# A change to a kernel

A Trainium2 kernel in raw Bass. Each change is traced through the code before it is run; then its result is given, and at the end why.

## The inputs

From the reference program:

~~~python
D_MODEL = 2048
BATCH = 1
SEQ = 256
DEPTH = 1
M_HEADS = 4
M_HEAD_DIM = 256
M_WIDTH = M_HEADS * M_HEAD_DIM
M_CHUNK = 64
M_CONV = 4
A_HEADS = 8
A_HEAD_DIM = 128
A_WIDTH = A_HEADS * A_HEAD_DIM
MOBA_BLOCK = 256
MOBA_TOPK = 3
Q_CHUNK = 16
REL_BUCKETS = 32
REL_MAX_DIST = 128
N_GROUPS = 4
EXP_PER_GROUP = 8
N_EXPERTS = N_GROUPS * EXP_PER_GROUP
TOP_K_IN_GROUP = 2
D_FF_EXPERT = 256
N_BRANCH = 2
RMS_EPS = 1e-6
LN_EPS = 1e-5
IN_COLS = 4 * M_WIDTH + 2 * M_HEADS + 3 * A_WIDTH + N_BRANCH * D_MODEL
kernel_name = 'hybrid_mlstm_moba_hmoe'
_drawn_inputs = setup_inputs
def setup_inputs(seed: int = 0) -> dict:
    key = jax.random.key(seed)
    ks = jax.random.split(key, 20)
    f32 = jnp.float32
    def nrm(k, shape, scale):
        return jax.random.normal(k, shape, f32) * scale
    i_bias = nrm(ks[4], (DEPTH, M_HEADS), 0.1)
    f_bias = jnp.linspace(3.0, 6.0, M_HEADS, dtype=f32)[None, :] + nrm(ks[5], (DEPTH, M_HEADS), 0.1)
    return {
        'x': nrm(ks[0], (BATCH, SEQ, D_MODEL), 1.0),
        'norm1_g': 1.0 + nrm(ks[1], (DEPTH, D_MODEL), 0.02),
        'w_in': nrm(ks[2], (DEPTH, D_MODEL, IN_COLS), D_MODEL ** -0.5),
        'conv_w': nrm(ks[3], (DEPTH, M_CONV, 2 * M_WIDTH), M_CONV ** -0.5),
        'if_bias': jnp.concatenate([i_bias, f_bias], axis=-1),
        'mnorm_g': 1.0 + nrm(ks[6], (DEPTH, M_WIDTH), 0.02),
        'w_branch_m': nrm(ks[7], (DEPTH, M_WIDTH, D_MODEL), M_WIDTH ** -0.5),
        'w_branch_a': nrm(ks[8], (DEPTH, A_WIDTH, D_MODEL), A_WIDTH ** -0.5),
        'w_out': nrm(ks[9], (DEPTH, D_MODEL, D_MODEL), D_MODEL ** -0.5),
        'rel_bias': nrm(ks[10], (REL_BUCKETS, A_HEADS), 0.5),
        'norm2_g': 1.0 + nrm(ks[11], (DEPTH, D_MODEL), 0.02),
        'w_grp': nrm(ks[12], (DEPTH, D_MODEL, N_GROUPS), D_MODEL ** -0.5),
        'b_grp': nrm(ks[13], (DEPTH, N_GROUPS), 0.01),
        'w_exp': nrm(ks[14], (DEPTH, D_MODEL, N_EXPERTS), D_MODEL ** -0.5),
        'b_exp': nrm(ks[15], (DEPTH, N_EXPERTS), 0.01),
        'w1': nrm(ks[16], (DEPTH, N_EXPERTS, D_MODEL, D_FF_EXPERT), D_MODEL ** -0.5),
        'w3': nrm(ks[17], (DEPTH, N_EXPERTS, D_MODEL, D_FF_EXPERT), D_MODEL ** -0.5),
        'w2': nrm(ks[18], (DEPTH, N_EXPERTS, D_FF_EXPERT, D_MODEL), D_FF_EXPERT ** -0.5),
        'final_g': 1.0 + nrm(ks[19], (D_MODEL,), 0.02),
    }
def setup_inputs(seed=0):
    import zlib
    import numpy as np
    out = dict(_drawn_inputs(seed))
    spreads = {}
    factors = {'mnorm_g': 3.285, 'b_grp': 4.928, 'b_exp': 11.581, 'final_g': 8.509, 'norm2_g': 2.76}
    for name, (base, spread) in spreads.items():
        noise = np.random.default_rng([zlib.crc32(name.encode()), seed]).standard_normal(out[name].shape)
        drawn = base * np.exp(spread * noise) if base else spread * noise
        out[name] = __import__('jax').numpy.asarray(drawn.astype(out[name].dtype))
    for name, factor in factors.items():
        out[name] = (out[name] * factor).astype(out[name].dtype)
    return out
~~~

## The kernel

This version passes the check below. Parts that the changes do not touch are left out, as marked.

~~~python
from contextlib import ExitStack, contextmanager
import numpy as np
import concourse.bass as bass
from concourse import mybir
F32 = mybir.dt.float32
F32R = mybir.dt.float32r
I32 = mybir.dt.int32
ALU = mybir.AluOpType
ACT = mybir.ActivationFunctionType
AX = mybir.AxisListType
ds = bass.ds
P = 128
T = 256
TT = T // P
D = 2048
DC = D // P
# ... lines 17 to 24 left out
FF = 256
FC = FF // P
# ... lines 27 to 34 left out
HALF_K = DC // 2
# ... lines 36 to 53 left out
SLOTS = 64
PAIRS = 2 * T
CHUNKS = T // SLOTS
GROUPS_OUT = TT * D // 512
REV = 384
G1_ROW, CONV_ROW, MN_ROW = 0, DC, DC + CONV * DC
G2_ROW = MN_ROW + M_WIDTH // P
PARAM_ROWS = G2_ROW + DC
# ... lines 62 to 72 left out
class Steps:
    def __init__(self, eng, sem):
        self.eng, self.sem, self.n, self.loops = eng, sem, 0, []
    def done(self, ins):
        ins.then_inc(self.sem, 1)
# ... lines 78 to 81 left out
        self.eng.wait_ge(self.sem, value)
# ... lines 83 to 92 left out
def layer(nc, x, norm1_g, w_in, conv_w, if_bias, mnorm_g, w_branch_m, w_branch_a, w_out, rel_bias,
          norm2_g, w_grp, b_grp, w_exp, b_exp, w1, w3, w2, final_g, onehot, out):
    ctx = ExitStack()
    with ctx:
        place = {"at": 2048, "end": 229 * 1000}
        def sb(name, shape, dt=F32, at=None):
            size = int(np.prod(shape[1:])) * 4
            where = place["at"] if at is None else at
            if at is None:
                place["at"] += (size + 31) // 32 * 32
            assert where + size <= place["end"], (name, where + size)
            return nc.alloc_sbuf_tensor_at(name, shape, dt, offset=where)
        def sem(name):
            return ctx.enter_context(nc.semaphore(name))
        KB = 1024
        AT_TOK = place["at"]
        AT_ACT = AT_TOK + 24 * KB
        AT_WRAW = AT_ACT + 32 * KB
        AT_WSPLIT = AT_WRAW + 32 * KB
        AT_GATES = AT_WSPLIT + 32 * KB
        AT_QK = AT_GATES + 32 * KB
        AT_SMALL = AT_QK + 32 * KB
        place["at"] = AT_SMALL
        tok = sb("tok", [P, 3, TT, M_WIDTH], at=AT_TOK)
        act_split = sb("act_split", [P, DC, 2, T], F32R, at=AT_ACT)
        wraw = sb("wraw", [P, RAW, HALF_K, UNIT], at=AT_WRAW)
        wsplit = sb("wsplit", [P, 2, HALF_K, 2, UNIT], F32R, at=AT_WSPLIT)
        gates = sb("gates", [P, 2 * DC, T], at=AT_GATES)
        xin = sb("xin", [P, TT, D], at=AT_GATES)
        qk = sb("qk", [P, 32, T], at=AT_QK)
        br_split = sb("br_split", [P, DC, 2, T], F32R, at=AT_QK)
        x2 = sb("x2", [P, TT, D], at=AT_TOK)
        xg = sb("xg", [P, DC, PAIRS + SLOTS], at=AT_TOK + 16 * KB)
        w13 = [sb("w13_a", [P, 2, 2, HALF_K, FF], at=AT_GATES), sb("w13_b", [P, 2, 2, HALF_K, FF], at=AT_WRAW)]
        AT_W2 = (place["end"] - 16 * KB) // 32 * 32
        w2s = [[sb("w2_a0", [P, FC, D], at=AT_GATES + 32 * KB), sb("w2_b0", [P, FC, D], at=AT_WRAW + 32 * KB)],
               [sb("w2_a1", [P, FC, D], at=AT_W2), sb("w2_b1", [P, FC, D], at=AT_WRAW + 48 * KB)]]
        x2lo = sb("x2lo", [P, TT, D], F32R, at=AT_QK)
        x2hi = sb("x2hi", [P, TT, D], F32R, at=AT_QK + 16 * KB)
        fin = sb("fin", [P, TT, D], at=AT_TOK + 16 * KB)
        fin_g = sb("fin_g", [P, D], at=AT_TOK + 32 * KB)
# ... lines 134 to 137 left out
        before = sb("before", [P, P])
# ... lines 139 to 141 left out
        g2T = sb("g2T", [P, DC])
        stat = sb("stat", [P, 64])
        power = sb("power", [P, TT])
        AT_PHASE = place["at"]
# ... lines 146 to 167 left out
        AT_EARLY = AT_CONV + 20 * KB
        param_rows = sb("param_rows", [PARAM_ROWS, P], at=AT_EARLY)
        wif_raw = sb("wif_raw", [P, DC, 2 * M_HEADS], at=AT_EARLY + 512)
        wif = sb("wif", [P, DC, 2, 2 * M_HEADS], F32R, at=AT_EARLY + 1024)
# ... lines 172 to 175 left out
        pre = sb("pre", [P, 2, T + CONV - 1], at=AT_CONV + 8 * KB)
        conv = sb("conv", [P, 2, 2, T], at=AT_CONV + 11 * KB)
        csig = sb("csig", [P, 2, T], at=AT_CONV + 16 * KB)
        diag = sb("diag", [P, TT, P], at=AT_CONV + 18 * KB)
        bsum = sb("bsum", [P, 2, 2, T], at=AT_CONV + 4 * KB)
        osum = sb("osum", [P, TT, UNIT], at=AT_CONV + 8 * KB)
        sqs = sb("sqs", [P, TT, UNIT], at=AT_CONV + 10 * KB)
        x2u = sb("x2u", [P, 2, TT, UNIT], at=AT_CONV + 12 * KB)
        x2T = sb("x2T", [P, 2, 2, T], at=AT_CONV + 16 * KB)
        xsq = sb("xsq", [P, TT, D], at=AT_QK)
        place["at"] = AT_PHASE
        wrt = sb("wrt", [P, DC, GROUPS + EXPERTS])
# ... lines 188 to 192 left out
        iota_s = sb("iota_s", [P, PAIRS])
        iota_c = sb("iota_c", [P, CHUNKS, SLOTS])
        assert place["at"] - 3 * KB - 256 < AT_CONV, "what is written while w_out streams"
# ... lines 196 to 210 left out
        sel = sb("sel", [P, TT, PAIRS], F32R)
        rms_rep = sb("rms_rep", [P, TT, P])
        assert place["at"] <= AT_W2
        slot_rms = sb("slot_rms", [P, PAIRS + SLOTS], at=AT_PHASE)
        xe = sb("xe", [P, 2, DC, SLOTS], at=AT_QK + 16 * KB)
        ys_hi = sb("ys_hi", [P, D], F32R, at=AT_QK + 24 * KB)
        ys_lo = [sb("ys_lo_left", [P, D // 2], F32R, at=AT_TOK + 52 * KB),
                 sb("ys_lo_right", [P, D // 2], F32R, at=AT_SEL)]
        place["at"] = AT_SEL + 4 * KB
        hid = sb("hid", [P, P])
        sg = sb("sg", [P, P])
# ... lines 222 to 227 stand in the diff
        ps = ctx.enter_context(nc.psum_tensor("ps", [P, 8, 512], F32))
        rev_dram = nc.dram_tensor("rev_dram", (A_HEADS, REV), F32, kind="Internal").ap()
        x_loaded = [sem("x_loaded_0"), sem("x_loaded_1")]
        par_loaded, late_loaded = sem("par_loaded"), sem("late_params_loaded")
        ident_ready, consts = sem("ident_ready"), sem("consts_ready")
        raw_loaded = [sem(f"raw_loaded{i}") for i in range(RAW)]
        rounded, split, used, acc_free = sem("rounded"), sem("split"), sem("used"), sem("acc_free")
        dve_s, pool_s = sem("dve_step"), sem("pool_step")
        squares, normed, turned, hi_ready, bank_free = (sem(n) for n in (
            "squares", "normed", "turned", "hi_ready", "bank_free"))
        param_turned, param_ready, wif_hi, wif_ready = (sem(n) for n in (
            "param_turned", "param_ready", "wif_hi", "wif_ready"))
        rev_summed, rev_ready, rev_stored, flip_loaded = (sem(n) for n in (
            "rev_summed", "rev_ready", "rev_stored", "bias_loaded"))
        conv_ready, conv_sig, first_tap, silu_done = (sem(n) for n in (
            "conv_ready", "conv_sigmoid", "first_tap", "silu_done"))
        if_products, if_copied, if_summed, absf_ready, expf_ready, onef_ready, lnf_ready, ls_ready, cum_summed, aa_ready = (
 sem(n) for n in ("if_products", "if_copied", "if_summed", "absf_ready", "expf_ready", "onef_ready", "lnf_ready",
                             "ls_ready", "cum_summed", "aa_ready"))
        aa_turned, aaT_ready, aa_spread, negM_ready, negM_turned, negMT_ready, mt_ready, expm_ready = (
            sem(n) for n in ("aa_turned", "aaT_ready", "aa_spread", "negM_ready", "negM_turned",
                             "negMT_ready", "mt_ready", "expm_ready"))
        o_ready, staged = sem("o_sigmoid_ready"), sem("staged")
        logits, scores, decay_arg, decay_exp = (sem(n) for n in (
            "logits_summed", "scores_summed", "decay_arg", "decay_exp"))
        negmax, prob_exp, prob_ready, scored_ready = (sem(n) for n in (
            "negmax_ready", "prob_exp", "prob_ready", "scored_ready"))
        prob_turned, num_summed, probT_ready, hm_ready, ha_summed, hm_turned, br_hi, br_lo = (
            sem(n) for n in ("prob_turned", "num_summed", "probT_ready", "hm_ready", "ha_summed",
                             "hm_turned", "branch_hi", "branch_lo"))
        root_go, root_done, gate_sig, y_sum, y_hi, y_ready = (sem(n) for n in (
            "root_go", "root_done", "gate_sigmoid", "y_sum", "y_hi", "y_ready"))
        x2_loaded, x2_ready, moe_par, iotas = (sem(n) for n in (
            "x2_loaded", "x2_ready", "expert_params_loaded", "iotas_ready"))
        squares2, x2_turned, x2T_ready, routed, wrt_ready = (sem(n) for n in (
            "squares2", "x2_turned", "x2T_ready", "router_summed", "router_weights_ready"))
        x2hi_ready, x2lo_ready = sem("x2hi_ready"), sem("x2lo_ready")
        gexp_go, gexp_done, mk_ready, rank_summed, sel_ready, xg_summed, xg_act, xg_dve, tab_ready = (
            sem(n) for n in ("group_exp_go", "group_exp_done", "chosen_ready", "rank_summed",
                             "selection_ready", "gathered", "gathered_even", "gathered_odd",
                             "table_ready"))
        w13_loaded = [[sem(f"w13{b}_{kh}_loaded") for kh in ("upper", "lower")] for b in "ab"]
        w2_loaded = [[sem(f"w2_loaded{slot}_{side}") for side in ("left", "right")] for slot in range(2)]
        xe_ready, h_summed, sg_ready, hid_ready, hid_turned, hidT_ready, y_summed, ys_ready = (
# ... lines 272 to 277 stand in the diff
            "final_g_loaded", "squares3", "squares_total", "out_stored", "x2g_ready"))
        out_ready = [sem("out_ready_0"), sem("out_ready_1")]
        dve_x = sem("dve_expert_step")
        win_v = w_in.rearrange("(h k p) n -> p h k n", h=2, p=P)
        wout_v = w_out.rearrange("(h k p) n -> p h k n", h=2, p=P)
        wbm_v = w_branch_m.rearrange("(k p) n -> p k n", p=P)
        wba_v = w_branch_a.rearrange("(k p) n -> p k n", p=P)
        x_v = x.rearrange("(t p) d -> p t d", p=P)
        out_v = out.rearrange("(t p) d -> p t d", p=P)
        w1_v = w1.rearrange("e (p c) f -> p e c f", c=DC)
        w3_v = w3.rearrange("e (p c) f -> p e c f", c=DC)
        w2_v = w2.rearrange("e (j p) n -> p e j n", p=P)
        def group_place(g):
            return g % 4 // 2, g // 4 * 2 + g % 2
# ... lines 292 to 297 stand in the diff
            with eng.If(most < SLOTS + 1):
                experts(1)
            with eng.Else():
                experts(CHUNKS)
            eng.end_ifs()
        @contextmanager
        def passes(eng, chunks, steps=None, per=0):
            if chunks == 1:
                yield 0
            elif steps is None:
                with eng.Fori(0, chunks) as c:
                    yield c
            else:
                with steps.loop(0, chunks, per) as c:
# ... lines 312 to 314 left out
        def _(sp):
            for t in range(TT):
                sp.dma_start(xin[:, t], x_v[:, t]).then_inc(x_loaded[t], 16)
            def load(slot, src, half):
                if half is not None:
                    sp.wait_ge(split, half + (1 - RAW))
                sp.dma_start(wraw[:, slot], src).then_inc(raw_loaded[slot], 16)
            def pair(col, half):
                for q in range(PAIR_HALVES):
                    load(q, win_v[:, q % 2, :, ds(col + (q // 2) * UNIT, UNIT)],
                         None if half is None else half + q)
            def pairs(start, units, col, unit):
                with sp.Fori(start, units // 2) as i:
                    pair(i * (2 * UNIT) + col, i * PAIR_HALVES + 2 * unit)
            pair(COL_QK, None)
            sp.dma_start(wif_raw[:], w_in[:, COL_IF:COL_QA].rearrange("(k p) n -> p k n", p=P)).then_inc(late_loaded, 16)
            sp.dma_start(ifb[:], if_bias.partition_broadcast(P)).then_inc(late_loaded, 16)
            sp.dma_start(relb[:], rel_bias).then_inc(late_loaded, 16)
            sp.dma_start(onehot_s[:], onehot).then_inc(late_loaded, 16)
            sp.dma_start(g2T[:], norm2_g.rearrange("(p c) -> p c", c=DC)).then_inc(late_loaded, 16)
            pairs(1, UNITS_QK, COL_QK, 0)
            sp.wait_ge(rev_ready, 1)
            sp.dma_start(rev_dram, rev[:]).then_inc(rev_stored, 16)
            sp.wait_ge(rev_stored, 16)
            for h in range(A_HEADS):
                sp.dma_start(bias_at[:, h], bass.AP(tensor=rev_dram.tensor, offset=h * REV + 1,
# ... lines 341 to 345 left out
            with sp.Fori(0, UNITS_BRANCH // 2) as i:
# ... lines 347 to 349 left out
            sp.wait_ge(br_lo, M_HEADS + 1)
            sp.dma_start(x2[:], x_v).then_inc(x2_loaded, 16)
            for q in range(PAIR_HALVES):
                load(q, wout_v[:, q // 2, :, (q % 2) * UNIT:(q % 2 + 1) * UNIT], 2 * UNIT_OUT + q)
            with sp.Fori(1, UNITS_OUT // 2) as i:
# ... lines 355 to 357 left out
            def load_hidden(b, e, kh):
                ks = slice(kh * HALF_K, (kh + 1) * HALF_K)
                for w, w_v in enumerate((w1_v, w3_v)):
                    sp.dma_start(w13[b][:, kh, w], w_v[:, e, ks]).then_inc(w13_loaded[b][kh], 16)
            def load_rows(slot, e_of, experts=(0, 1)):
                for h in range(2):
                    cols = slice(h * (D // 2), (h + 1) * (D // 2))
                    for b in experts:
                        sp.dma_start(w2s[slot][b][:, :, cols],
                                     w2_v[:, e_of(b), :, cols]).then_inc(w2_loaded[slot][h], 16)
            sp.wait_ge(y_ready, UNITS_BRANCH + 1)
            for kh in range(2):
                load_hidden(0, 0, kh)
            for kh in range(2):
                sp.wait_ge(split, HALVES + 2 * kh - 2)
                load_hidden(1, 1, kh)
            sp.wait_ge(used, HALVES - 1)
            load_rows(0, lambda b: b, (1,))
            sp.wait_ge(used, HALVES)
            load_rows(1, lambda b: b + 2, (1,))
# ... lines 378 to 393 stand in the diff
                        next_hidden(i)
                        sp.wait_ge(y_summed, i * (2 * chunks) + 1)
                        load_rows(slot, lambda b: ds(i * 2 + (b + 2), 1))
                sp.wait_ge(xe_ready, EXPERTS * chunks)
                sp.dma_start(fin_g[:], final_g.partition_broadcast(P)).then_inc(fing_loaded, 16)
            by_most(sp, experts)
            for h in range(2):
                for t in range(TT):
                    cols = slice(h * (D // 2), (h + 1) * (D // 2))
                    sp.wait_ge(out_ready[t], h + 1)
                    sp.dma_start(out_v[:, t, cols], fin[:, t, cols]).then_inc(out_stored, 16)
            sp.wait_ge(out_stored, 16 * 2 * TT)
        @block.gpsimd
        def _(pool):
            steps = Steps(pool, pool_s)
            for primed in (silu_done, hm_turned, ha_summed, br_lo, y_sum, y_ready, x2_ready, h_summed,
                           mix_turned, hid_turned, hid_ready, hidT_ready, slots_ready, y_summed, ys_ready, scattered, added):
# ... lines 411 to 427 left out
            def root(col, n, turn):
                pool.wait_ge(root_go, turn)
# ... lines 430 to 447 left out
            pool.iota(iota_e[:], pattern=[[1, EXPERTS]], base=-SLOTS, channel_multiplier=0,
                      allow_small_or_imprecise_dtypes=True)
            pool.iota(iota_s[:], pattern=[[1, PAIRS]], base=0, channel_multiplier=0,
                      allow_small_or_imprecise_dtypes=True)
            pool.iota(iota_c[:], pattern=[[SLOTS, CHUNKS], [1, SLOTS]], base=0,
# ... lines 453 to 456 left out
        def _(act):
# ... lines 458 to 463 left out
            def round_half(q, turn, half):
                act.wait_ge(raw_loaded[q % RAW], turn)
                if half is not None:
                    act.wait_ge(used, half - 1)
                act.activation(wsplit[:, q % 2, :, 0], wraw[:, q % RAW], ACT.Copy).then_inc(rounded, 1)
# ... lines 469 to 472 left out
            for g in range(DC // 2):
                if g % (DC // 4) == 0:
                    round_half(g // (DC // 4), 16, None)
                    act.wait_ge(param_ready, 1)
                act.wait_ge(turned, g + 1)
                for c in range(2):
                    act.activation(act_split[:, 2 * g + c, 0], ps[:, g, c * T:(c + 1) * T], ACT.Copy,
                                   scale=params[:, G1_ROW + 2 * g + c:G1_ROW + 2 * g + c + 1]).then_inc(hi_ready, 1)
# ... lines 481 to 486 left out
            def conv_pair(i):
                for u in range(2):
# ... lines 489 to 495 left out
                    for b in range(2):
                        last = act.activation(conv[:, u, b], pre[:, b, 0:T], ACT.Copy,
                                              scale=params[:, ds(i * 4 + (CONV_ROW + 2 * u + b), 1)])
# ... lines 499 to 502 left out
            act.activation(wif[:, :, 0], wif_raw[:], ACT.Copy).then_inc(wif_hi, 1)
# ... lines 504 to 510 left out
            act.activation(lsg[:], lsg[:], ACT.Exp, scale=-1.0).then_inc(expf_ready, 1)
# ... lines 512 to 523 left out
            act.activation(expm[:], expm[:], ACT.Exp, scale=-1.0).then_inc(expm_ready, 1)
            round_one(UNIT_VA, 5, UNITS_VA // 2 - 1)
            with act.Fori(0, M_HEADS) as i:
# ... lines 527 to 542 left out
                for a in range(2):
                    act.wait_ge(ha_summed, i * 2 + (a + 2))
                    act.activation(br_split[:, ds(i * 2 + (8 + a), 1), 0], ps[:, 4 + a, 0:T], ACT.Copy).then_inc(br_hi, 1)
                act.wait_ge(hm_turned, i + 2)
                for c in range(2):
                    act.activation(br_split[:, ds(i * 2 + c, 1), 0], ps[:, 6, c * T:(c + 1) * T], ACT.Copy,
                                   scale=params[:, ds(i * 2 + (MN_ROW + c), 1)]).then_inc(br_hi, 1)
# ... lines 550 to 556 left out
            def y_round(n):
                act.wait_ge(y_sum, n + 2)
                act.activation(act_split[:, ds(n * 2, 2), 0], bsum[:, 0], ACT.Copy).then_inc(y_hi, 1)
# ... lines 560 to 573 left out
            def x2T_copy(u, n):
                act.wait_ge(x2_turned, n + 1)
                act.activation(x2T[:, u], ps[:, u], ACT.Copy).then_inc(x2T_ready, 1)
            def out_unit(i, u, end=False):
# ... lines 578 to 588 left out
                act.activation(x2[:, :, cols], x2u[:, u], ACT.Copy)
                act.activation(x2hi[:, :, cols], x2u[:, u], ACT.Copy).then_inc(x2hi_ready, 1)
# ... lines 591 to 601 left out
                    out_unit(i, u)
            out_unit(UNITS_OUT // 2 - 1, 0, end=True)
            out_unit(UNITS_OUT // 2 - 1, 1, end=True)
            act.wait_ge(gexp_go, 1)
            for t in range(TT):
                last = act.activation(rt[:, 4, t, 0:GROUPS], lr[:, t, 0:GROUPS], ACT.Exp, bias=sc[:, 1, t:t + 1],
                                      accum_out=sc[:, 2, t:t + 1])
            last.then_inc(gexp_done, 1)
            act.wait_ge(gexp_go, 2)
            act.activation(sc[:, 6], sc[:, 5], ACT.Exp).then_inc(gexp_done, 1)
            for n, c in enumerate(gathers):
# ... lines 613 to 621 stand in the diff
                        s = i * chunks + c
                        act.activation(spare[:], ident[:, 0:1], ACT.Sigmoid)
                        for b in range(2):
                            n = s * 2 + b
                            act.wait_ge(h_summed, n + 2)
                            act.wait_ge(hid_ready, n + 1)
                            act.activation(sg[:], ps[:, 0, 0:P], ACT.Sigmoid).then_inc(sg_ready, 1)
                            act.wait_ge(hid_turned, n + 2)
                            act.wait_ge(y_summed, s * 2 + 1)
                            act.activation(hidT[:, b], ps[:, 1, 0:P], ACT.Copy).then_inc(hidT_ready, 1)
                        act.wait_ge(scattered, s * GROUPS_OUT + 1)
                        act.wait_ge(slots_ready, s + 2)
                        for h in range(2):
                            act.wait_ge(y_summed, s * 2 + (h + 2))
                            act.activation(ys_hi[:, h * (D // 2):(h + 1) * (D // 2)],
                                           ps[:, 2 + 2 * h:4 + 2 * h].rearrange("p a n -> p (a n)"),
                                           ACT.Copy, scale=slot_w[:, 0:1]).then_inc(ys_rounded, 1)
                for g in range(GROUPS_OUT):
                    t, n = group_place(g)
                    act.wait_ge(added, (EXPERTS // 2 * chunks - 1) * GROUPS_OUT + g + 2)
# ... lines 642 to 644 left out
            by_most(act, experts)
# ... lines 646 to 648 left out
            for h in range(2):
                cols = slice(h * (D // 2), (h + 1) * (D // 2))
                act.activation(fin[:, 0, cols], x2g[:, 0, cols], ACT.Copy, scale=stat[:, 42:43]).then_inc(out_ready[0], 1)
        @block.tensor
        def _(pe):
# ... lines 654 to 662 left out
            for g in range(DC // 2):
# ... lines 664 to 669 left out
            def channel_half(banks, q, first, last_half):
                w = wsplit[:, q % 2]
                for b in range(2):
                    for k in range(HALF_K):
                        a = act_of(q, k)
                        pe.matmul(banks[b], w[:, k, 0, b * P:(b + 1) * P], a, start=first and k == 0,
                                  stop=False)
                        last = pe.matmul(banks[b][:, 0:T], w[:, k, 1, b * P:(b + 1) * P], a[:, 0],
                                         start=False, stop=last_half and k == HALF_K - 1)
                last.then_inc(used, 1)
            def act_of(q, k):
                return act_split[:, (q % 2) * HALF_K + k]
            def token_half_in_place(banks, q, first, last_half):
                w = wsplit[:, q % 2]
                for t in range(TT):
                    for k in range(HALF_K):
                        a = act_of(q, k)
                        hi, lo = (a[:, part, t * P:(t + 1) * P] for part in range(2))
                        pe.matmul(banks[t][:, 0:UNIT], hi, w[:, k, 0], start=first and k == 0, stop=False)
                        pe.matmul(banks[t][:, 0:UNIT], hi, w[:, k, 1], start=False, stop=False)
                        last = pe.matmul(banks[t][:, 0:UNIT], lo, w[:, k, 0], start=False,
                                         stop=last_half and k == HALF_K - 1)
                last.then_inc(used, 1)
            def token_half(banks, q, first, last_half, rows_half=None):
                rows_half = q % 2 if rows_half is None else rows_half
                w = wsplit[:, q % 2]
                for t in range(TT):
                    for k in range(HALF_K):
                        a = act_of(rows_half, k)
                        pe.matmul(banks[t], a[:, 0, t * P:(t + 1) * P], w[:, k], start=first and k == 0,
                                  stop=False)
                        last = pe.matmul(banks[t][:, 0:UNIT], a[:, 1, t * P:(t + 1) * P], w[:, k, 0],
                                         start=False, stop=last_half and k == HALF_K - 1)
                last.then_inc(used, 1)
            def half(kind, q, half_no, unit_no, bank=0):
                pe.wait_ge(split, half_no + 1)
                if q % 2 == 0 and unit_no is not None:
# ... lines 707 to 715 left out
            for q in range(PAIR_HALVES):
                pe.wait_ge(bank_free, min(DC, (q + 1) * HALF_K))
# ... lines 718 to 723 left out
            for k in range(DC):
                last = pe.matmul(ps[0:4 * M_HEADS, 4], wif[:, k].rearrange("p a n -> p (a n)"),
                                 act_split[:, k].rearrange("p a t -> p (a t)"), start=k == 0, stop=k == DC - 1)
# ... lines 727 to 755 left out
            with pe.Fori(0, M_HEADS) as i:
# ... lines 757 to 780 left out
                for t, parts in enumerate(([(0, 0)], [(1, 0), (2, 1)])):
                    for n, (c, s) in enumerate(parts):
# ... lines 783 to 800 left out
            with pe.Fori(0, UNITS_BRANCH // 2) as i:
                for q in range(PAIR_HALVES):
# ... lines 803 to 806 left out
                    for b in range(2):
                        bank = ps[:, 4 * (1 - q // 2) + 2 * (q % 2) + b]
                        for k in range(HALF_K):
                            a = br_split[:, (q % 2) * HALF_K + k]
                            pe.matmul(bank, w[:, k, 0, b * P:(b + 1) * P], a, start=k == 0, stop=False)
                            last = pe.matmul(bank[:, 0:T], w[:, k, 1, b * P:(b + 1) * P], a[:, 0],
                                             start=False, stop=k == HALF_K - 1)
# ... lines 814 to 850 left out
            out_pair(UNITS_OUT // 2 - 1, end=True)
            route(UNITS_OUT // 2 - 1, 0)
            turn_x2(1, UNITS_OUT - 1)
            route(UNITS_OUT // 2 - 1, 1).then_inc(routed, 1)
            pe.wait_ge(mk_ready, 1)
            pe.matmul(ps[:, 1, 0:EXPERTS], before_r[:], mk[:, 0], start=True, stop=True)
            pe.matmul(ps[:, 1, EXPERTS:2 * EXPERTS], ones_r[:], mk[:, 0], start=True, stop=False)
            pe.matmul(ps[:, 1, EXPERTS:2 * EXPERTS], before_r[:], mk[:, 1], start=False, stop=True)
            for t in range(TT):
                last = pe.matmul(ps[:, 1, 2 * EXPERTS:3 * EXPERTS], ones_r[:], mk[:, t], start=t == 0, stop=t == TT - 1)
            last.then_inc(rank_summed, 1)
# ... lines 862 to 878 stand in the diff
                for k in range(DC):
                    if k % HALF_K == 0:
                        pe.wait_ge(w13_loaded[b][k // HALF_K], i * 32 + 32)
                    for f in range(FC):
                        last = pe.matmul(
                            ps[f * SLOTS:(f + 1) * SLOTS, 0, 0:2 * P].rearrange("p (w f) -> p w f", w=2),
                            xe[:, b, k], w13[b][:, k // HALF_K, :, k % HALF_K, f * P:(f + 1) * P],
                            start=k == 0, stop=k == DC - 1)
                    if k == HALF_K - 1:
                        last.then_inc(upper_used, 1)
                last.then_inc(h_summed, 1)
            def turn(s, b):
                pe.wait_ge(hidT_ready, s * 2 + (b + 1))
                if b == 0:
                    pe.wait_ge(slots_ready, s + 1)
                if b == 1:
                    pe.wait_ge(mix_ready, s + 1)
                    for t in range(TT):
                        last = pe.transpose(ps[:, 1, P + t * P:P + (t + 1) * P], mix[:, t], ident[:])
                    last.then_inc(mix_turned, 1)
                pe.wait_ge(hid_ready, s * 2 + (b + 2))
                pe.transpose(ps[:, 1, 0:P], hid[:], ident[:]).then_inc(hid_turned, 1)
            def rows(load_no, s, slot):
                pe.wait_ge(hidT_ready, s * 2 + 3)
                pe.wait_ge(ys_ready, s * 2 + 1)
                for n in range(4):
                    if n % 2 == 0:
                        pe.wait_ge(w2_loaded[slot][n // 2], load_no * 32 + 32)
                    for f in range(FC):
                        for b in range(2):
                            last = pe.matmul(ps[b * SLOTS:(b + 1) * SLOTS, 2 + n],
                                             hidT[:, b, f * SLOTS:(f + 1) * SLOTS],
                                             w2s[slot][b][:, f, n * 512:(n + 1) * 512],
                                             start=f == 0, stop=f == FC - 1)
                    if n % 2 == 1:
                        last.then_inc(y_summed, 1)
            def scatter(s, groups):
                for g in groups:
                    if g % 4 == 0:
                        pe.wait_ge(ys_ready, s * 2 + (g // 4 + 2))
                        pe.wait_ge(slots_ready, s + 2)
                    pe.wait_ge(added, s * GROUPS_OUT + max(1, g))
                    t, n = group_place(g)
                    to_tokens = slot_of[:, t * P:(t + 1) * P]
                    pe.matmul(ps[:, 6 + g % 2], to_tokens, ys_hi[:, n * 512:(n + 1) * 512], start=True, stop=False)
                    pe.matmul(ps[:, 6 + g % 2], to_tokens, ys_lo[n // 2][:, n % 2 * 512:(n % 2 + 1) * 512],
# ... lines 925 to 930 stand in the diff
                            with pe.Fori(0, chunks) as c:
                                s = i * chunks + c
                                for b in range(2):
                                    hidden(i, s, b)
                                    turn(s, b)
# ... lines 936 to 944 stand in the diff
                    scatter(i - 1, (0, 1, 2))
                    turn(i, 0)
                    hidden(i, i, 1)
                    scatter(i - 1, (3, 4, 5))
                    turn(i, 1)
                    scatter(i - 1, (6, 7))
                    rows(load_no, i, slot)
                with pe.Fori(0, EXPERTS // 4 - 1) as j:
                    pair(j * 2 + 1, j, 1)
                    pair(j * 2 + 2, j + 1, 0)
                pair(EXPERTS // 2 - 1, EXPERTS // 4 - 1, 1)
                scatter(EXPERTS // 2 - 1, range(GROUPS_OUT))
            by_most(pe, experts)
        @block.vector
        def _(dve):
# ... lines 960 to 966 left out
            def sum_halves(outs, banks):
                for o, bank in zip(outs, banks):
                    last = dve.tensor_reduce(o, halves_sum(bank), AX.X, ALU.add)
                last.then_inc(acc_free, 1)
            def rms(col, out_col, n, turn):
                dve.tensor_scalar(stat[:, out_col:out_col + n], stat[:, col:col + n], 1.0 / D, RMS_EPS,
                                  ALU.mult, ALU.add).then_inc(root_go, 1)
                dve.wait_ge(root_done, turn)
# ... lines 975 to 987 left out
            for c in range(DC):
                if c % HALF_K == 0:
                    split_half(c // HALF_K, c // HALF_K)
# ... lines 991 to 998 left out
            def conv_pair(i, steps):
                for u in range(2):
# ... lines 1001 to 1012 left out
                    for j in range(1, CONV):
                        for b in range(2):
                            tap = params[:, ds(i * 4 + (CONV_ROW + j * DC + 2 * u + b), 1)]
# ... lines 1016 to 1210 left out
            dve.tensor_tensor(wrt[:], wrt[:], params[:, G2_ROW:].unsqueeze(2).to_broadcast([P, DC, n_r]),
# ... lines 1212 to 1303 left out
            for t in range(TT):
                dve.tensor_scalar(rms_rep[:, t], ones[:], stat[:, 22 + t:23 + t], None, ALU.mult)
# ... lines 1306 to 1316 left out
            for t in range(TT):
                last = dve.tensor_scalar(sel[:, t], iota_s[:], stat[:, 44 + t:45 + t], None, ALU.is_equal)
            steps.done(last)
            for t in range(TT):
                last = dve.scalar_tensor_tensor(sel[:, t], iota_s[:], stat[:, 46 + t:47 + t], sel[:, t].bitcast(F32),
# ... lines 1322 to 1324 left out
            steps.done(dve.tensor_scalar(sc[:, W_1], sc[:, E_EXP], 1.0, None, ALU.add))
            steps.done(dve.tensor_tensor(sc[:, W_1], sc[:, W_1], sc[:, GSUM], ALU.mult))
            steps.done(dve.reciprocal(sc[:, W_1], sc[:, W_1]))
            steps.done(dve.tensor_tensor(sc[:, W_2], sc[:, W_1], sc[:, E_EXP], ALU.mult))
            steps.done(dve.tensor_tensor(wt[:], oh[:, :, 0], by_token(W_1, EXPERTS), ALU.mult))
            steps.done(dve.tensor_tensor(rt[:, 3], oh[:, :, 1], by_token(W_2, EXPERTS), ALU.mult))
            dve.tensor_tensor(wt[:], wt[:], rt[:, 3], ALU.add)
            dve.tensor_reduce(stat[:, 35:36], table[:, 0], AX.X, ALU.max)
            for c in range(CHUNKS):
                last = dve.tensor_scalar(starts[:, :, c], table[:, 1], float(c * SLOTS), float(PAIRS), ALU.add, ALU.min)
            steps.done(last)
            dve.tensor_copy(starts_i[:], starts[0:1])
# ... lines 1337 to 1359 stand in the diff
                        last = dve.tensor_scalar(mix[:, t, b * SLOTS:(b + 1) * SLOTS],
                                                 iota_c[:, ds(c, 1)].rearrange("p c s -> p (c s)"),
                                                 rank[:, t, ds(i * 2 + b, 1)], wt[:, t, ds(i * 2 + b, 1)],
                                                 ALU.is_equal, ALU.mult)
                last.then_inc(mix_ready, 1)
            def silu(s, b):
                dve.wait_ge(sg_ready, s * 2 + (b + 1))
                dve.wait_ge(hid_turned, s * 2 + (b + 1))
                steps_x.done(dve.tensor_tensor(hid[:], sg[:], ps[:, 0, 0:P], ALU.mult))
                dve.tensor_tensor(hid[:], hid[:], ps[:, 0, P:2 * P], ALU.mult).then_inc(hid_ready, 1)
            def slots(s):
                dve.wait_ge(mix_turned, s + 2)
# ... lines 1372 to 1376 left out
                for h in range(2):
                    dve.wait_ge(ys_rounded, s * 2 + (h + 1))
                    dve.scalar_tensor_tensor(ys_lo[h][:], ps[:, 2 + 2 * h:4 + 2 * h].rearrange("p a n -> p (a n)"),
                                             slot_w[:, 0:1], ys_hi[:, h * (D // 2):(h + 1) * (D // 2)].bitcast(F32),
                                             ALU.mult, ALU.subtract).then_inc(ys_ready, 1)
            def add(s, groups):
                for g in groups:
                    dve.wait_ge(scattered, s * GROUPS_OUT + (g + 2))
                    dve.wait_ge(added, s * GROUPS_OUT + 1)
                    t, n = group_place(g)
                    cols = x2[:, t, n * 512:(n + 1) * 512]
                    dve.tensor_tensor(cols, cols, ps[:, 6 + g % 2], ALU.add).then_inc(added, 1)
# ... lines 1389 to 1395 stand in the diff
                            tokens_in(i, c, s)
                            for b in range(2):
                                silu(s, b)
                            slots(s)
# ... lines 1400 to 1406 stand in the diff
                    with steps_x.loop(1, EXPERTS // 2, 2) as i:
                        tokens_in(i, 0, i)
                        ys_split(i - 1)
                        silu(i, 0)
                        add(i - 1, (0, 1, 2))
                        silu(i, 1)
                        add(i - 1, (3, 4, 5, 6, 7))
                        slots(i)
                    ys_split(EXPERTS // 2 - 1)
                    for g in range(GROUPS_OUT):
                        add(EXPERTS // 2 - 1, (g,))
                        if g > 0:
                            gained(chunks, g - 1)
                if chunks > 1:
                    for g in range(GROUPS_OUT - 1):
                        gained(chunks, g)
                gained(chunks, GROUPS_OUT - 1)
            def gained(chunks, g):
                if g == 0:
                    dve.wait_ge(fing_loaded, 16)
                dve.wait_ge(added, (EXPERTS // 2 * chunks - 1) * GROUPS_OUT + g + 2)
# ... lines 1428 to 1430 left out
            by_most(dve, experts)
# ... lines 1432 to 1458 left out
~~~

## The check

Each version is built for the chip and then run in the instruction-level simulator with its race detector on. The run must end, and the outputs must be finite and agree with the reference within bounds. A version can fail by a data race, a semaphore race, a deadlock, NaN or inf, wrong values, a read of memory that it has not written, or a refusal by the build. The simulator fills memory that was never written with NaN and refuses most reads of bytes that still belong to an earlier tile.

## Change 1, to the kernel above

~~~diff
--- before.py
+++ after.py
@@ -222,6 +222,7 @@
         spare = sb("spare", [P, 1])
         slot_w = sb("slot_w", [P, 1])
         mix = sb("mix", [P, TT, P])
+        xe_first = sb("xe_first", [P, DC, SLOTS], at=AT_TOK + 52 * KB)
         assert place["at"] <= AT_W2
         slot_of = sb("slot_of", [P, T], F32R, at=AT_ONES_R)
         hidT = sb("hidT", [P, 2, P], at=AT_IOTA_S)
@@ -272,6 +273,8 @@
             sem(n) for n in ("xe_ready", "hidden_summed", "hidden_sigmoid", "hid_ready", "hid_turned",
                              "hidT_ready", "ye_summed", "ye_ready"))
         upper_used = sem("upper_chunks_used")
+        first_rms_summed, first_rms_ready, first_xe = (sem(n) for n in (
+            "first_rms_summed", "first_rms_ready", "first_xe_ready"))
         mix_ready, mix_turned, slots_ready, scattered, added, ys_rounded = (sem(n) for n in (
             "mix_ready", "mix_turned", "slots_ready", "scattered", "added", "ye_rounded"))
         fing_loaded, squares3, squares_total, out_stored, x2g_ready = (sem(n) for n in (
@@ -292,6 +295,9 @@
         def halves_sum(bank):
             return bank.rearrange("p (a n) -> p n a", a=2)
         gathers = [*range(12), None, *range(12, DC)]
+        GATHER_BANKS, COMMON_GATHERS, BEHIND = 6, 3, 3
+        def gather_bank(n):
+            return ps[:, 2 + n % GATHER_BANKS]
         def by_most(eng, experts):
             eng.wait_ge(tab_ready, 1)
             most = eng.value_load(most_i[0:1, 0:1], min_val=0, max_val=T)
@@ -378,16 +384,29 @@
             sp.wait_ge(routed, 1)
             sp.wait_ge(x2lo_ready, UNITS_OUT)
             load_rows(1, lambda b: b + 2, (0,))
-            sp.wait_ge(xg_summed, DC + 1)
-            load_rows(0, lambda b: b, (0,))
             def experts(chunks):
+                def upper(i, b):
+                    sp.wait_ge(upper_used, i * (2 * chunks) + (2 * chunks - 1 + b))
+                    load_hidden(b, ds(i * 2 + (b + 2), 1), 0)
+                def lower(i, b):
+                    sp.wait_ge(h_summed, i * (2 * chunks) + (2 * chunks + b))
+                    load_hidden(b, ds(i * 2 + (b + 2), 1), 1)
                 def next_hidden(i):
                     for b in range(2):
-                        sp.wait_ge(upper_used, i * (2 * chunks) + (2 * chunks - 1 + b))
-                        load_hidden(b, ds(i * 2 + (b + 2), 1), 0)
-                        sp.wait_ge(h_summed, i * (2 * chunks) + (2 * chunks + b))
-                        load_hidden(b, ds(i * 2 + (b + 2), 1), 1)
-                next_hidden(0)
+                        upper(i, b)
+                        lower(i, b)
+                def last_rows_of_first():
+                    sp.wait_ge(xg_summed, DC + 1)
+                    load_rows(0, lambda b: b, (0,))
+                if chunks == 1:
+                    upper(0, 0)
+                    last_rows_of_first()
+                    lower(0, 0)
+                    upper(0, 1)
+                    lower(0, 1)
+                else:
+                    last_rows_of_first()
+                    next_hidden(0)
                 with sp.Fori(0, EXPERTS // 4 - 1) as j:
                     for slot in range(2):
                         i = j * 2 + (slot + 1)
@@ -613,9 +632,9 @@
                 if n % 2 == 0:
                     act.wait_ge(xg_summed, n + 1)
                     if c is None:
-                        act.activation(slot_rms[:, 0:PAIRS], ps[:, n % 8], ACT.Copy).then_inc(xg_act, 1)
+                        act.activation(slot_rms[:, SLOTS:PAIRS], gather_bank(n)[:, SLOTS:], ACT.Copy).then_inc(xg_act, 1)
                     else:
-                        act.activation(xg[:, c, 0:PAIRS], ps[:, n % 8], ACT.Copy, scale=g2T[:, c:c + 1]).then_inc(xg_act, 1)
+                        act.activation(xg[:, c, 0:PAIRS], gather_bank(n), ACT.Copy, scale=g2T[:, c:c + 1]).then_inc(xg_act, 1)
             def experts(chunks):
                 with act.Fori(0, EXPERTS // 2) as i:
                     with passes(act, chunks) as c:
@@ -862,17 +881,48 @@
             pe.wait_ge(sel_ready, 1)
             pe.wait_ge(x2lo_ready, UNITS_OUT)
             parts = [part[:].rearrange("p t (q c) -> p t c q", c=DC) for part in (x2hi, x2lo)]
-            for n, c in enumerate(gathers):
-                if n >= 8:
-                    pe.wait_ge((xg_act, xg_dve)[n % 2], (n - 8) // 2 + 1)
+            for t in range(TT):
+                last = pe.matmul(ps[:, 1, 0:SLOTS], rms_rep[:, t], sel[:, t, 0:SLOTS].bitcast(F32), start=t == 0,
+                                 stop=t == TT - 1)
+            last.then_inc(first_rms_summed, 1)
+            def gather(n):
+                c = gathers[n]
+                if n >= GATHER_BANKS:
+                    pe.wait_ge((xg_act, xg_dve)[n % 2], (n - GATHER_BANKS) // 2 + 1)
                 for t in range(TT):
                     if c is None:
-                        last = pe.matmul(ps[:, n % 8], rms_rep[:, t], sel[:, t].bitcast(F32), start=t == 0, stop=t == TT - 1)
+                        last = pe.matmul(gather_bank(n), rms_rep[:, t], sel[:, t].bitcast(F32), start=t == 0, stop=t == TT - 1)
                         continue
                     for k, part in enumerate(parts):
-                        last = pe.matmul(ps[:, n % 8], part[:, t, c], sel[:, t], start=t == 0 and k == 0,
+                        last = pe.matmul(gather_bank(n), part[:, t, c], sel[:, t], start=t == 0 and k == 0,
                                          stop=t == TT - 1 and k == 1)
                 last.then_inc(xg_summed, 1)
+            for n in range(COMMON_GATHERS):
+                gather(n)
+            def first_hidden(k):
+                if k == 0:
+                    pe.wait_ge(hid_ready, 1)
+                if k % HALF_K == 0:
+                    pe.wait_ge(w13_loaded[0][k // HALF_K], 32)
+                pe.wait_ge(first_xe, k + 1)
+                for f in range(FC):
+                    last = pe.matmul(
+                        ps[f * SLOTS:(f + 1) * SLOTS, 0, 0:2 * P].rearrange("p (w f) -> p w f", w=2),
+                        xe_first[:, k], w13[0][:, k // HALF_K, :, k % HALF_K, f * P:(f + 1) * P],
+                        start=k == 0, stop=k == DC - 1)
+                if k == HALF_K - 1:
+                    last.then_inc(upper_used, 1)
+                if k == DC - 1:
+                    last.then_inc(h_summed, 1)
+            def gather_with_first_hidden():
+                done = 0
+                for n in range(COMMON_GATHERS, DC + 1):
+                    gather(n)
+                    if gathers[n] is not None and gathers[n] >= BEHIND:
+                        first_hidden(done)
+                        done += 1
+                for k in range(done, DC):
+                    first_hidden(k)
             def hidden(i, s, b):
                 pe.wait_ge(xe_ready, s * 2 + (b + 1))
                 pe.wait_ge(hid_ready, s * 2 + (b + 1))
@@ -925,6 +975,8 @@
                               start=False, stop=True).then_inc(scattered, 1)
             def experts(chunks):
                 if chunks > 1:
+                    for n in range(COMMON_GATHERS, DC + 1):
+                        gather(n)
                     with pe.Fori(0, EXPERTS // 4) as j:
                         for slot in range(2):
                             i = j * 2 + slot
@@ -936,9 +988,10 @@
                                 rows(j, s, slot)
                                 scatter(s, range(GROUPS_OUT))
                     return
-                for b in range(2):
-                    hidden(0, 0, b)
-                    turn(0, b)
+                gather_with_first_hidden()
+                turn(0, 0)
+                hidden(0, 0, 1)
+                turn(0, 1)
                 rows(0, 0, 0)
                 def pair(i, load_no, slot):
                     hidden(i, i, 0)
@@ -1337,23 +1390,34 @@
             dve.tensor_copy(most_i[:], stat[0:1, 35:36]).then_inc(tab_ready, 1)
             dve.memset(xg[:, :, PAIRS:], 0.0)
             dve.memset(slot_rms[:, PAIRS:], 0.0)
-            def gathered():
+            def gathered(first):
+                dve.wait_ge(first_rms_summed, 1)
+                dve.tensor_copy(slot_rms[:, 0:SLOTS], ps[:, 1, 0:SLOTS]).then_inc(first_rms_ready, 1)
+                dve.wait_ge(first_rms_ready, 1)
                 for n, c in enumerate(gathers):
+                    if n % 2 == 0 and first and c is not None:
+                        dve.wait_ge(xg_act, n // 2 + 1)
+                        dve.tensor_tensor(xe_first[:, c], xg[:, c, 0:SLOTS], slot_rms[:, 0:SLOTS],
+                                          ALU.mult).then_inc(first_xe, 1)
                     if n % 2 == 1:
                         dve.wait_ge(xg_summed, n + 1)
-                        dve.tensor_scalar(xg[:, c, 0:PAIRS], ps[:, n % 8], g2T[:, c:c + 1], None, ALU.mult).then_inc(xg_dve, 1)
+                        if first:
+                            dve.scalar_tensor_tensor(xe_first[:, c], gather_bank(n)[:, 0:SLOTS], g2T[:, c:c + 1],
+                                                     slot_rms[:, 0:SLOTS], ALU.mult, ALU.mult).then_inc(first_xe, 1)
+                        dve.tensor_scalar(xg[:, c, 0:PAIRS], gather_bank(n), g2T[:, c:c + 1], None, ALU.mult).then_inc(xg_dve, 1)
                 dve.wait_ge(xg_act, DC // 2 + 1)
                 dve.wait_ge(xg_dve, DC // 2)
             steps_x = Steps(dve, dve_x)
-            def tokens_in(i, c, s, before_copies=None):
+            def tokens_in(i, c, s, experts=(0, 1)):
                 starts_at = [dve.value_load(starts_i[0:1, ds(i * 2 + b, 1), ds(c, 1)], min_val=0, max_val=PAIRS)
-                             for b in range(2)]
-                if before_copies:
-                    before_copies()
+                             for b in experts]
+                if len(experts) == 1:
+                    gathered(True)
                 dve.wait_ge(h_summed, s * 2 + 1)
-                for b, at in enumerate(starts_at):
+                for b, at in zip(experts, starts_at):
                     factors = slot_rms[:, ds(at, SLOTS)].unsqueeze(1).to_broadcast([P, DC, SLOTS])
-                    dve.tensor_tensor(xe[:, b], xg[:, :, ds(at, SLOTS)], factors, ALU.mult).then_inc(xe_ready, 1)
+                    dve.tensor_tensor(xe[:, b], xg[:, :, ds(at, SLOTS)], factors,
+                                      ALU.mult).then_inc(xe_ready, 3 - len(experts))
                 dve.wait_ge(mix_turned, s + 1)
                 for b in range(2):
                     for t in range(TT):
@@ -1389,7 +1453,7 @@
             def experts(chunks):
                 steps_x.n = 0
                 if chunks > 1:
-                    gathered()
+                    gathered(False)
                     with steps_x.loop(0, EXPERTS // 2, 2 * chunks) as i:
                         with steps_x.loop(0, chunks, 2) as c:
                             s = i * chunks + c
@@ -1400,7 +1464,7 @@
                             ys_split(s)
                             add(s, range(GROUPS_OUT))
                 else:
-                    tokens_in(0, 0, 0, before_copies=gathered)
+                    tokens_in(0, 0, 0, (1,))
                     for b in range(2):
                         silu(0, b)
                     slots(0)
~~~

### Trace

1. Hunks in order.
 - Layout: `xe_first` [P,16,64] F32 is placed at AT_TOK+52 KB.
 - Semaphores: three new ones, `first_rms_summed`, `first_rms_ready`, `first_xe`.
 - `gather_bank(n)` is bank 2+n%6, where the old code used n%8.
 - SP: `last_rows_of_first` moves after `upper(0, 0)` when chunks == 1.
 - ACT: gathers read the new banks, and the None gather copies only slots 64 to 511.
 - PE: early rms product in bank 1, three common gathers, then gathers interleaved with `first_hidden` in bank 0.
 - DVE: `gathered(first)` builds `xe_first`; `tokens_in(..., (1,))` increments `xe_ready` by 2.

2. Space. `xe_first` takes 16·64·4 = 4096 B, so 52 to 56 KB from AT_TOK. `xg` takes 16·576·4 = 36 KB from 16 KB, ending at 52 KB. `wraw` begins at 24+32 = 56 KB. The fixed address does not move `place["at"]`. Two others use these bytes: the tail of `act_split` and `ys_lo_left`.

3. Is `act_split` still being read when `xe_first` is written? DVE first waits `first_rms_summed`, incremented by a PE matmul issued after all the w_out and routing products. The Trainium skill (TensorE) states that matmuls start and complete in program order, so the reads are over.

4. Does `ys_lo_left` overwrite `xe_first` too soon? `ys_split(0)` waits `ys_rounded`, whose ACT instruction waits `y_summed`, incremented by `rows(0,0,0)`. That PE work follows every `first_hidden`, which closes it.

5. The rms product writes `ps[:, 1, 0:SLOTS]` after `sel_ready`. Bank 1 held the ranks. The old gather n=1 overwrote the same bank behind the same waits, with no extra one, so rank readers must already be finished for that write as well. `rms_rep` is written on DVE ahead of both `sel` passes, and was formerly read behind `sel_ready` alone. The line that increments `sel_ready` is left out. Operands are [128,128] F32 and [128,64] bitcast to F32, accumulated over t with start at t=0. The next writer of bank 1 is `turn`, which waits `hid_ready` ≥ 2, produced by DVE after it has read the bank.

6. Who writes `slot_rms`? DVE copies 0:64, ACT copies 64:512 (448 columns on both sides), and DVE memsets 512:576. These are disjoint and complete. Its bytes coincide with `wrt` (16·36·4 = 2304 B), last read by routing matmuls ahead of the gathers. DVE waits `first_rms_ready` ≥ 1 before using its own copy; that wait covers the same-engine read-after-write.

7. Bank reuse by hand. n=6 reuses bank 2 from n=0 and waits `xg_act` ≥ 1. n=7 waits `xg_dve` ≥ 1, given by n=1. n=8 waits `xg_act` ≥ 2, given by n=2. n=12 waits `xg_act` ≥ 4, given by n=6. n=16 waits `xg_act` ≥ 6, given by n=10. Six is even, so parity keeps the right consumer. On odd n, DVE reads the bank twice and puts `xg_dve` on the second read, so PE cannot overwrite between the two.

8. `first_xe` order. n=0 waits `xg_act` ≥ 1 and writes c=0. n=1 writes c=1. n=12 is None and is skipped. n=13 writes c=12, n=14 waits `xg_act` ≥ 8 (the None copy gave 7) and writes c=13, and n=16 waits 9 and writes c=15. So the semaphore reads c+1 exactly when chunk c is present, as `first_hidden(k)` requires.

9. Can PE and DVE wait on each other? PE issues gathers 0 to 2, then needs `tab_ready`, which DVE gives before `gathered`. At n=3 PE runs `first_hidden(0)`, needing gather 0 only. At n=11 it is k=8; at n=13, k=9; at n=16, k=12; then 13 to 15 follow. Every needed gather is already issued, and ACT's gather loop stands outside `by_most`. No cycle appears.

10. Does `first_hidden` disturb another accumulation? It owns bank 0, while gathers own 2 to 7. Its two f outputs start at partitions 0 and 64, in different quadrants, so each start clears its own quadrants. Bank 0 was overwritten by the old gather 0 behind the same waits. `h_summed` goes from the primed 1 to 2 at k=15, and `upper_used` to 1 at k=7, just what `upper(0,0)` and `lower(0,0)` wait for.

11. SP order. `upper(0,0)` refills `w13_a` upper after expert 0's upper reads. `w2_a0` lies at AT_QK, over `x2lo`, and still waits `xg_summed` ≥ 17. PE reaches that count without `w2_a0`. `upper(0,1)` waits `upper_used` ≥ 2, from `hidden(0,0,1)`. Loads keep full-count waits of 32.

12. `xe` lies over `x2hi`. The write of `xe[:, 1]` comes after `xg_act` ≥ 9 and `xg_dve` ≥ 8, hence after all gathers. `sg` and `hid` cover `rms_rep` (1 KB); `sg` is written after `h_summed` ≥ 2 and `hid` later, both after the None gather.

13. `xe_ready` gets 3−1 = 2 at once, so `hidden(0,0,1)` waiting 2 passes; later pairs add 1 each, totalling 2+30 = 32 for SP. Is an increment of 2 legal on a compute instruction? The Trainium skill's overview lists compute semaphores as incrementing by 1, while DMA needs 16. `then_inc` takes a value, and no printed line shows a refusal of 2. This stays a residual build risk.

14. Values. Expert 0 chunk 0 must start at slot 0. `starts` adds c·64 = 0 to `table[:, 1]`; its computation is left out, but an exclusive prefix gives 0. Even c uses (psum·g)·rms through `xg`, odd c the same product directly. `scalar_tensor_tensor` has one PSUM tensor input, with other operands in SBUF starting at partition 0, so it is legal.

15. With chunks > 1, PE finishes gathers 3 to 16 before its loop, DVE calls `gathered(False)`, which still fills slots 0:64, and SP keeps the old order. `tokens_in` defaults to both experts, each incrementing by 1. Nothing waits on `first_xe` there.

16. Weighing. No race, cycle or uninitialised read was found. The riskiest new access is DVE's write and PE's read of `xe_first` between gathers, closed by `pe.wait_ge(first_xe, k + 1)` with one increment per chunk in order. The increment of 2 and the unseen start of expert 0 are the remaining doubts. The forecast is a pass.

Verdict before the run: it passes the check (chance of passing: 85 in 100).

### Result

The version passed the check. It also gave the right result on a Trainium2 chip.

## Why change 1 passed

A near version failed with a data race:

~~~text
PsumBankConflict: PSUM bank conflict (core 0): DVE READ(ps) and the earlier Activation READ(ps) both use PSUM bank 2, partitions 0-31, and nothing orders them: the earlier instruction is Activation instruction #268 and engine DVE is only synchronized with Activation instructions through #267.
Prior Instruction I-1569 : ACT Activation wait:S[gathered]>=1 out=[dt.float32@xg_58_set:[[9216, 128], [1, 512]]] in=[dt.float32@ps_set+1024:[[4096, 128], [1, 512]], 0, dt.float32@g2T_77_set:[[16, 128], [1, 1]], 0] func=ActivationFunctionType.Copy  update:S[gathered_even]++1
[cut]
~~~

From that version to this one (the hunks that bear on the fault; 4 others are left out):

~~~diff
--- before.py
+++ after.py
@@ -1399,9 +1396,13 @@
                 dve.wait_ge(first_rms_ready, 1)
                 for n, c in enumerate(gathers):
-                    dve.wait_ge(xg_summed, n + 1)
-                    if first and c is not None:
-                        dve.scalar_tensor_tensor(xe_first[:, c], gather_bank(n)[:, 0:SLOTS], g2T[:, c:c + 1],
-                                                 slot_rms[:, 0:SLOTS], ALU.mult, ALU.mult).then_inc(first_xe, 1)
+                    if n % 2 == 0 and first and c is not None:
+                        dve.wait_ge(xg_act, n // 2 + 1)
+                        dve.tensor_tensor(xe_first[:, c], xg[:, c, 0:SLOTS], slot_rms[:, 0:SLOTS],
+                                          ALU.mult).then_inc(first_xe, 1)
                     if n % 2 == 1:
+                        dve.wait_ge(xg_summed, n + 1)
+                        if first:
+                            dve.scalar_tensor_tensor(xe_first[:, c], gather_bank(n)[:, 0:SLOTS], g2T[:, c:c + 1],
+                                                     slot_rms[:, 0:SLOTS], ALU.mult, ALU.mult).then_inc(first_xe, 1)
                         dve.tensor_scalar(xg[:, c, 0:PAIRS], gather_bank(n), g2T[:, c:c + 1], None, ALU.mult).then_inc(xg_dve, 1)
                 dve.wait_ge(xg_act, DC // 2 + 1)
~~~

The easiest place to break is the first expert's tokens from even gathers, where ACT already reads the PSUM bank. The near version had DVE wait `xg_summed` ≥ n+1 for every n and read `gather_bank(n)` for every n but the None gather. ACT waits on the same count, so at n=0 both read bank 2 with no order between them. The message names that pair: Activation waiting `gathered` ≥ 1 and reading `ps_set+1024` (1024/512 = bank 2), against a DVE read of bank 2, partitions 0-31.

Here an even n does `dve.wait_ge(xg_act, n // 2 + 1)`, then reads `xg[:, c, 0:SLOTS]` in SBUF. That wait orders ACT's write of `xg` before DVE's read, and DVE leaves the bank alone. Odd n has DVE as its only reader. With `n % GATHER_BANKS` and six banks, ACT reads banks 2, 4, 6 and DVE reads 3, 5, 7 in every round. An even bank can therefore be released to PE on `xg_act` alone, and PE's `gather` needs no wait on `first_xe`.

The rule is the message's: two engines' accesses to one bank and the same partitions must be ordered, reads included. The Trainium skill's PSUM page says the same per bank and quadrant, and has it as a hardware error on trn2. The near version on a chip: not run.

The trace in hindsight. The forecast was right. Steps 7 and 8 hold the deciding facts: even n waits `xg_act`, odd n has DVE as the bank's reader. The trace never asked whether ACT and DVE read one bank unordered, and step 16 put the main risk in `xe_first` instead.
Step 5, "formerly read behind `sel_ready` alone": false; the old gather 12 came after PE's `xg_dve` ≥ 2 wait at n=11.
Step 13, "later pairs add 1 each": false; each of the 15 later pairs adds 2, giving the 30.
Step 14, "even c uses ... through `xg`, odd c the same product directly": false from c=12 on; 12 and 14 are direct, 13 and 15 go through `xg`.
The pass settles step 13's doubt about an increment of 2. Step 5's `sel_ready` and step 14's start of expert 0 rested on left-out lines.

To carry over. When a change gives a PSUM bank a second reading engine, check that the two reads are ordered with each other and not only behind the matmul, or that the second reader takes the SBUF copy behind the first engine's semaphore.
